# A change to a kernel

A Trainium2 kernel in raw Bass. Each change is traced through the code before it is run; then its result is given, and at the end why.

## The inputs

From the reference program:

~~~python
D_MODEL = 1024
BATCH = 1
SEQ = 512
DEPTH = 2
P_DIM = 256
D_FF = 2816
ML_HEADS = 4
ML_QK_DIM = 64
ML_V_DIM = 128
ML_CHUNK = 64
SW_Q_HEADS = 8
SW_KV_HEADS = 2
SW_HEAD_DIM = 64
WINDOW = 128
REL_BUCKETS = 32
REL_MAX_DIST = 128
EPS = 1e-6
ML_QK_W = ML_HEADS * ML_QK_DIM
ML_V_W = ML_HEADS * ML_V_DIM
SW_Q_W = SW_Q_HEADS * SW_HEAD_DIM
SW_KV_W = SW_KV_HEADS * SW_HEAD_DIM
SPLITS = (ML_QK_W, ML_QK_W, ML_V_W, ML_V_W, ML_HEADS, ML_HEADS, SW_Q_W, SW_KV_W, SW_KV_W, D_MODEL, D_MODEL)
D_IN = 2 * ML_QK_W + 2 * ML_V_W + 2 * ML_HEADS + SW_Q_W + 2 * SW_KV_W + 2 * D_MODEL
CHUNK = 128
D_MIX = D_MODEL
GMLP_HEADS = 4
GMLP_HEAD_DIM = 64
GMLP_W = GMLP_HEADS * GMLP_HEAD_DIM
SSD_HEADS = 6
SSD_HEAD_DIM = 64
SSD_W = SSD_HEADS * SSD_HEAD_DIM
SSD_GROUPS = 2
SSD_STATE = 64
SSD_CONV = 4
SSD_XBC = SSD_W + 2 * SSD_GROUPS * SSD_STATE
MLA_HEADS = 6
MLA_NOPE = 64
MLA_ROPE = 32
MLA_V = 64
MLA_W = MLA_HEADS * MLA_V
MLA_Q_RANK = 384
MLA_KV_RANK = 256
ROPE_BASE = 10000.0
def setup_inputs(seed=0):
    out = dict(first_inputs(seed))
    for name, value in second_inputs(seed + 1).items():
        if name != "x":
            out[name + "_2"] = value
    return out
def setup_inputs(seed=0):
    import zlib
    import numpy as np
    out = dict(_drawn_inputs(seed))
    spreads = {}
    factors = {'b_igate': 64.0,
     'q_norm': 6.9,
     'k_norm': 5.016,
     'sinks': 8.0,
     'ple_norm': 3.348,
     'norm_mix_g_2': 3.145,
     'gmlp_v_norm_g_2': 8.0,
     'gmlp_b_s_2': 8.0,
     'ssd_conv_b_2': 3.773,
     'ssd_norm_g_2': 18.49,
     'mla_q_norm_g_2': 8.0,
     'mla_kv_norm_g_2': 8.0,
     'norm_mlp_g_2': 2.956,
     'final_norm_g_2': 7.833,
     'ssd_d_2': 8.0}
    for name, (base, spread) in spreads.items():
        noise = np.random.default_rng([zlib.crc32(name.encode()), seed]).standard_normal(out[name].shape)
        drawn = base * np.exp(spread * noise) if base else spread * noise
        out[name] = __import__('jax').numpy.asarray(drawn.astype(out[name].dtype))
    for name, factor in factors.items():
        out[name] = (out[name] * factor).astype(out[name].dtype)
    return out
~~~

## The kernel

This version passes the check below. Parts that the changes do not touch are left out, as marked.

~~~python
from contextlib import ExitStack
import concourse.bass as bass
from concourse import mybir
F32 = mybir.dt.float32
F32R = mybir.dt.float32r
ALU = mybir.AluOpType
ACT = mybir.ActivationFunctionType
AX = mybir.AxisListType
P = 128
S = 512
D = 1024
KT = D // P
NT = S // P
# ... lines 14 to 31 left out
MLA_D = 96
# ... lines 33 to 51 left out
C_IDENT, C_ROT, C_DUP0, C_DUP1, C_MQS, C_MSQ, C_TRI, C_BACK = [P * n for n in range(8)]
C_SEL = C_ROT + MLA_D
CONSTS = 8 * P
TOEP = 384
TOEP_REP = P // SW_H
class Block1:
    base_slab, slabs, base_tile, tiles = 0, B1_SLABS, 0, B1_TILES
    norms, base_norm = 4, 0
class Block2:
    base_slab, slabs = 2 * B1_SLABS, B2_SLABS
    base_tile, tiles = 2 * B1_TILES, B2_TILES
    norms, base_norm = 2, 8
class Last:
    norms, base_norm = 0, 12
def at(layer, per_layer, const, i=None, step=0):
    e = const if layer is None else layer * per_layer + const
    return e if i is None else e + i * step
def program(nc, a):
    ctx = ExitStack()
    with ctx:
        cursor = [16512]
        def place(name, shape, dt=F32, offset=None):
            size = 4
            for n in shape[1:]:
                size *= n
            if offset is None:
                offset = cursor[0]
                cursor[0] += (size + 31) // 32 * 32
            return nc.alloc_sbuf_tensor_at(name, shape, dt, offset=offset)
        def sem(name):
            return ctx.enter_context(nc.semaphore(name))
        par2 = place("par2", [P, R2])
        p2 = place("p2", [P, 2 * R2 + KT])
        first_gains = place("first_gains", [P, 5 * KT])
        small = place("small", [P, 64])
        g_first = small[:, 48:48 + KT]
        d_skip_now = place("d_skip_now", [P, 3])
# ... lines 89 to 95 stand in the diff
        cursor[0] = 9 * 2048
        x_sb = place("x_sb", [P, KT, S])
        xh = place("xh", [P, KT, S], F32R)
        xl = place("xl", [P, KT, S], F32R)
        raw = [place(f"raw{n}", [P, SLAB]) for n in range(RAW_SLOTS)]
        wh = [place(f"wh{n}", [P, SLAB], F32R) for n in range(SPLIT_SLOTS)]
        wl = [place(f"wl{n}", [P, SLAB], F32R) for n in range(SPLIT_SLOTS)]
        tmp_all = place("tmp_all", [P, 4, S])
        tmp = [tmp_all[:, n, :] for n in range(4)]
        rstd = place("rstd", [P, S])
        acc = place("acc", [P, S])
        var = place("var", [P, S])
        const = place("const", [P, CONSTS])
        ones = place("ones", [P, P])
        union = cursor[0]
        gate_h = place("gate_h", [P, KT, 8], F32R)
        gate_l = place("gate_l", [P, KT, 8], F32R)
        gate_raw = place("gate_raw", [P, KT, 8])
        sel4 = place("sel4", [ML_H, P])
        a_col = place("a_col", [P, NT, SSD_H], offset=union + 1024)
        dt_col = place("dt_col", [P, NT, SSD_H], offset=union + 1024 + 96)
        c_col = place("c_col", [P, NT, ML_H])
        assert cursor[0] <= 63 * 2048 and union + 1280 <= cursor[0]
        cursor[0] = 63 * 2048
        bias_at = cursor[0]
        bias = place("bias", [P, SW_H, 2 * P])
        rope = place("rope", [MLA_D, 2, S], offset=bias_at)
        region = cursor[0]
        assert region % 2048 == 0
        def at_kb(name, kb, shape, dt=F32):
            return place(name, shape, dt, offset=region + int(kb * 1024))
        hh = at_kb("hh", 0, [P, FT, S], F32R)
# ... lines 128 to 135 left out
        toep = place("toep", [P, TOEP], offset=bias_at)
# ... lines 137 to 141 left out
        sv_tok = at_kb("sv_tok", 36, [P, NT, P])
        kk = at_kb("kk", 38, [P, SW_KV, S])
        num_sb = at_kb("num_sb", 50, [P, ML_H, S])
        hbl = at_kb("hbl", 50, [P, 4, S], F32R)
        ml_w = at_kb("ml_w", 58, [P, 1280])
        ml_p = at_kb("ml_p", 63, [P, 1280])
        neg_m = at_kb("neg_m", 76, [P, S])
        neg_md = at_kb("neg_md", 78, [P, S])
        gate = [at_kb(f"gate{n}", kb, [P, S])
                for n, kb in enumerate((80, 82, 84, 86, 44, 46, 48, 42, 58, 60, 62, 64, 66))] + tmp[0:3]
        ml_rows = [at_kb(f"ml_row{n}", 68 + 2 * n, [ML_H, S]) for n in range(4)]
        ml_rows += [at_kb(f"ml_row{4 + n}", 58 + 2 * n, [ML_H, S]) for n in range(5)]
        qk_sq = at_kb("qk_sq", 58, [P, 5, S])
        lg = at_kb("lg", 68, [P, 2, SW_G, 2 * P])
        pt_sb = at_kb("pt_sb", 76, [P, 2, SW_G, P])
        mh = at_kb("mh", 24, [P, KT, S], F32R)
        ml = at_kb("ml", 0, [P, KT, S], F32R)
        gate_sg = at_kb("gate_sg", 0, [P, KT, S])
        p_tok = at_kb("p_tok", 16, [P, NT, 2 * P])
        pth = at_kb("pth", 20, [P, 2, S], F32R)
        ptl = at_kb("ptl", 24, [P, 2, S], F32R)
        proj2 = at_kb("proj2", 0, [P, 18, S])
        q96 = at_kb("q96", 0, [MLA_D, MLA_H, S])
        k96 = at_kb("k96", 12, [MLA_D, MLA_H, S])
        conv = at_kb("conv", 36, [P, 5, S])
        xs_tok = at_kb("xs_tok", 46, [P, NT, 384])
        v_tok = at_kb("v_tok", 46, [P, NT, 384])
        cqh = at_kb("cqh", 52, [P, 3, S], F32R)
        cql = at_kb("cql", 58, [P, 3, S], F32R)
        ckh = at_kb("ckh", 64, [P, 2, S], F32R)
        ckl = at_kb("ckl", 68, [P, 2, S], F32R)
        gv_sq = at_kb("gv_sq", 72, [P, 2, S])
        gv_tok = at_kb("gv_tok", 76, [P, NT, 2 * P])
        ws_t = at_kb("ws_t", 80, [P, 4, P])
        ws_raw = at_kb("ws_raw", 82, [P, 4, P])
        cb = at_kb("cb", 72, [P, 1280])
        sd_w = at_kb("sd_w", 77, [P, 1280])
        sd_p = at_kb("sd_p", 82, [P, 1280])
        y_sq = at_kb("y_sq", 77, [P, 3, S])
        c_sq = at_kb("c_sq", 14, [P, 5, S])
        k_rot = at_kb("k_rot", 26, [P, S])
        rot_sin = at_kb("rot_sin", 28, [P, S])
        v_ft = at_kb("v_ft", 30, [P, 2, S])
        prob = at_kb("prob", 60, [P, 4, S])
        prob_t = [at_kb(f"prob_t{n}", kb, [P, NT, S]) for n, kb in ((0, 72), (1, 52))]
        y_sb = at_kb("y_sb", 16, [P, KT, S])
        out_tok = at_kb("out_tok", 32, [P, NT, D])
        assert region + 88 * 1024 <= nc.sbuf_usable_end, (region + 88 * 1024, nc.sbuf_usable_end)
        ident = const[:, C_IDENT:C_IDENT + P]
        dup = [const[:, c:c + P] for c in (C_DUP0, C_DUP1)]
        mask_qs = const[:, C_MQS:C_MQS + P]
        mask_sq = const[:, C_MSQ:C_MSQ + P]
        rot96 = const[0:MLA_D, C_ROT:C_ROT + MLA_D]
        tri_st = const[:, C_TRI:C_TRI + P]
        bank = [ctx.enter_context(nc.psum_tensor(f"bank{n}", [P, S], F32)) for n in range(4)]
        mb = ctx.enter_context(nc.psum_tensor("mb", [P, 4, S], F32))
        B4, B5, B6, B7 = (mb[:, n, :] for n in range(4))
        scratch = nc.dram_tensor("toeplitz_rows", [SW_H, P, TOEP], F32, kind="Internal").ap()
        names = """split_done slab_used hi_ready tile_ready tile_evacuated setup_first setup_const setup_rows setup_rel
            setup_read setup_t setup_copied rel_psum toep_row toep_out toep_in consts_ready
            x_final sq_ready ss_ready ss_psum inv_var rstd_ready xl_ready
            silu_done hidden_ready gate_landed gate_split gates_psum gate_pre log1p ml_rows_done emt_done
            v_turned v_copied c_turned c_copied bc_ready bc_copied w_ready sc_ready p_ready pv_done abs_done
            head_done num_sq ml_ss ml_inv ml_rs ml_bc ml_bc_read mo_done ha_rounded ha_ready
            qk_squared qk_ss qk_inv qk_rs qk_bc qk_bc_read qk_normed kk_psum kk_copied
            lg_ready lg_read mx_ready ex_ready pn_ready pt_ready pt_copied o_ready o_done
            sig_done mixed_ready p_landed p_turned pt_split sg_done kr_landed
            gelu_done gv_squared gv_ss gv_inv gv_rs gv_normed gv_turned gv_copied ws_landed ws_turned ws_copied
            gm_psum gm_done conv_done conv_silu z_silu xs_turned xs_copied
            dt_pre dt_log dt_rows_done dcol_turned dcol_copied cb_ready cb_copied abc_ready abc_copied sw_ready
# ... lines 212 to 219 left out
        def tiles_out(B, L, t, i=None, step=0):
            return at(L, B.tiles, B.base_tile + t + 1 + TILE_BANKS, i, step)
        def tiles_in(B, L, t, i=None, step=0):
# ... lines 223 to 229 left out
        def _(sp):
            def load(B, L, n, view, src, i=None, step=0):
                need = sp.lower_val(at(L, B.slabs, B.base_slab + n + 1, i, step))
                sp.dma_start(view(raw[n % RAW_SLOTS]), src).wait_op(s.split_done, need, "sem-ge")\
# ... lines 234 to 236 left out
            def cols(w, L, c0, width, i=None, step=0):
                c = c0 if i is None else i * step + c0
                sl = slice(c0, c0 + width) if i is None else bass.ds(c, width)
                return w[bass.ds(L, 1), :, sl].rearrange("l (k p) c -> p (l k) c", p=P)
            def rows2c(w, L, r0, c0, i=None, step=0):
                sl = slice(r0, r0 + 2 * P) if i is None else bass.ds(i * step + r0, 2 * P)
                return w[bass.ds(L, 1), sl, c0:c0 + S].rearrange("l (k p) c -> p (l k) c", p=P)
            sp.dma_start(ident, a["const_pack"][:, C_IDENT:C_IDENT + P]).then_inc(s.setup_first, 16)
            for t in range(NT):
                sp.dma_start(x_tok[:, t, :], a["x"][0, t * P:(t + 1) * P, :]).then_inc(x_landed[t], 16)
            def ffn(L, wi, wo, n):
                with sp.Fori(0, FT // 2) as i:
# ... lines 249 to 252 left out
                for half in range(2):
                    n0 = n + 2 * FT + half * (FT // 2)
                    with sp.Fori(0, 2) as i:
# ... lines 256 to 259 left out
            with sp.Fori(0, 2) as L:
                ffn(L, a["ffn1_wi"], a["ffn1_wo"], S_FFN1)
                sp.wait_ge(s.toep_out, 16)
                need = sp.lower_val(tiles_out(Block1, L, T_FFN1 + 43))
                sp.dma_start(bias[:], bass.AP(scratch.tensor, P - 1, [[TOEP - 1, P], [P * TOEP, SW_H], [1, 2 * P]]))\
                  .wait_op(s.tile_evacuated, need, "sem-ge").then_inc(s.toep_in, 16)
                with nc.allow_non_contiguous_dma("eight columns and parameters of a few bytes"):
                    need = sp.lower_val(L + 1)
                    sp.dma_start(gate_raw[:], cols(a["w_in"], L, GATE_COL, 8)).wait_op(s.gate_split, need, "sem-ge")\
                      .then_inc(s.gate_landed, 16)
                    for c, name in ((0, "b_igate"), (1, "b_fgate")):
                        sp.dma_start(b_gate_now[:, c:c + 1], a[name][bass.ds(L, 1), :].rearrange("l h -> h l"))\
                          .then_inc(s.small_landed, 16)
                sp.dma_start(sinks_now[:], a["sinks"][bass.ds(L, 1), :].to_broadcast([P, SW_H])).then_inc(s.small_landed, 16)
                with sp.Fori(0, 3) as i:
                    for u in range(4):
                        load(Block1, L, S_IN + u, as3(KT, P), cols(a["w_in"], L, u * P, P, i, 4 * P), i, 4)
                for u in range(6):
                    load(Block1, L, S_IN + 12 + u, as3(KT, P), cols(a["w_in"], L, SQ_COL + u * P, P))
                with sp.Fori(0, 4) as i:
                    for u in range(4):
                        load(Block1, L, S_GATE + u, as3(KT, P), cols(a["w_in"], L, GA_COL + u * P, P, i, 4 * P), i, 4)
                for n, w in ((S_A, "w_a"), (S_B, "w_b")):
                    for u in range(4):
                        load(Block1, L, n + u, as3(4, 2 * P), cols(a[w], L, u * 2 * P, 2 * P))
                with sp.Fori(0, 2) as i:
                    for j in range(4):
                        load(Block1, L, S_OUT + j, as3(KT, P), cols(a["w_out"], L, j * P, P, i, 4 * P), i, 4)
                ffn(L, a["ffn2_wi"], a["ffn2_wo"], S_FFN2)
                for j in range(KT):
                    if j == 5:
                        need = sp.lower_val(tiles_out(Block1, L, T_FFN2 + 51))
                        sp.dma_start(p_tok[:], a["p"][bass.ds(L, 1), 0].rearrange("l (t p) c -> p (l t) c", p=P))\
                          .wait_op(s.tile_evacuated, need, "sem-ge").then_inc(s.p_landed, 16)
                    load(Block1, L, S_PLE + j, as3(KT, P), cols(a["w_ple_gate"], L, j * P, P))
                for d in range(2):
                    load(Block1, L, S_PLE + 8 + d, as3(2, S), cols(a["w_ple"], L, d * S, S))
            sp.wait_ge(s.lg_read, 16)
            sp.dma_start(rope[:], a["rope_pack"]).then_inc(s.rope_landed, 16)
            with sp.Fori(0, 2) as L:
                B = Block2
                w_in = a["w_in_2"]
                view = lambda c0, c1: (lambda r: r[:, 0:KT * MLA_D].rearrange("p (k c) -> p k c", k=KT)[:, :, c0:c1])
                for u, tile in enumerate(ORDER2):
                    if u == 4:
# ... lines 305 to 311 stand in the diff
                                sp.dma_start(dt_now[:, c:c + 1], a[name][bass.ds(L, 1), :].rearrange("l h -> h l"))\
                                  .then_inc(s.small_landed, 16)
                            for half in range(2):
                                skip = a["ssd_d_2"][bass.ds(L, 1), :].rearrange("l (i two) -> l two i", two=2)[:, half, :]
                                sp.dma_start(d_skip_now[half * 64:half * 64 + 64], skip.to_broadcast([64, 3]))\
                                  .then_inc(s.small_landed, 16)
                    if u == U_DT:
                        with nc.allow_non_contiguous_dma("six columns"):
                            load(B, L, S2_IN + u, view(0, SSD_H), cols(w_in, L, DT_COL, SSD_H))
                            sp.dma_start(view(64, MLA_D)(raw[(S2_IN + u) % RAW_SLOTS]), cols(w_in, L, KR_COL, 32))\
                              .then_inc(s.kr_landed, 16)
                    else:
                        c0 = tile * P if tile < 12 else CQ_COL + (tile - 13) * P
                        load(B, L, S2_IN + u, as3(KT, P), cols(w_in, L, c0, P))
                for u in range(3):
                    load(B, L, S2_QB + u, as3(3, 2 * MLA_D), cols(a["mla_w_qb_2"], L, u * 2 * MLA_D, 2 * MLA_D))
                for u in range(3):
                    load(B, L, S2_KVB + u, as3(2, 2 * P), cols(a["mla_w_kvb_2"], L, u * 2 * P, 2 * P))
                with sp.Fori(0, 2) as i:
                    for j in range(4):
                        load(B, L, S2_OUT + j, as3(KT, P), cols(a["w_out_2"], L, j * P, P, i, 4 * P), i, 4)
                for half in range(2):
                    n0 = S2_MLP + half * 2 * HALF2
                    with sp.Fori(0, HALF2 // 4) as i:
                        for f in range(4):
                            load(B, L, n0 + f, as3(KT, P),
                                 cols(a["mlp_w1_2"], L, (half * HALF2 + f) * P, P, i, 4 * P), i, 4)
                    for dh in range(2):
                        with sp.Fori(0, 2) as i:
                            for q in range(4):
                                load(B, L, n0 + HALF2 + 8 * dh + q, as3(2, S),
                                     rows2c(a["mlp_w2_2"], L, half * HALF2 * P + q * 2 * P, dh * S, i, 8 * P), i, 4)
            for t in range(NT):
                sp.wait_ge(s.fin_copied, 2 * t + 2)
                sp.dma_start(a["out"][0, t * P:(t + 1) * P, :], out_tok[:, t, :]).then_inc(s.stored, 16)
            sp.wait_ge(s.stored, 16 * NT)
        @block.gpsimd
        def _(gp):
# ... lines 350 to 358 left out
            gp.tensor_copy(rel_wide[:], rel[:, :, None].to_broadcast([33, SW_H, TOEP_REP])).then_inc(s.consts_ready, 1)
# ... lines 360 to 366 left out
        def _(pe):
# ... lines 368 to 424 left out
            def turn(out, in_, k=P):
                if k == P:
                    return pe.transpose(out, in_, ident)
                return pe.matmul(out, in_, const[0:k, C_IDENT:C_IDENT + k], start=True, stop=True)
# ... lines 429 to 479 left out
            def mlstm(L):
# ... lines 481 to 489 left out
                for t in range(NT):
                    if t >= 2:
                        pe.wait_ge(s.v_copied, at(L, 5, t - 1))
                    for j in range(4):
                        last = turn(mb[:, 2 + t % 2, j * P:(j + 1) * P], proj[:, 4 + j, t * P:(t + 1) * P])
# ... lines 495 to 503 left out
                def minus_m(h):
                    if h:
                        pe.wait_ge(s.p_ready, at(L, 16, 4 * h))
                    if h < ML_H:
                        lhs, rhs = const[0:ML_H, C_IDENT + h:C_IDENT + h + 1].to_broadcast([ML_H, P]), acc[0:ML_H, :]
# ... lines 509 to 514 left out
                for h in range(ML_H):
                    tile, half = h // 2, 64 * (h % 2)
                    def scores(j):
# ... lines 518 to 525 left out
                        pe.matmul(mb[:, 1 - j % 2, 0:S - j * P], proj[half:half + 64, 2 + tile, j * P:(j + 1) * P],
# ... lines 527 to 568 left out
            def branch(L, n, t, h, l, ds=(0, 1)):
                for d in ds:
                    unit(Block1, L, n, t + d, h, l, kts=4, c0=d * P, pitch=2 * P, new=d == 0)
            def swa(L):
                pe.wait_ge(s.qk_squared, at(L, 1, 1))
                for u in range(5):
# ... lines 575 to 577 left out
                    last = pe.matmul(out, const[:, C_SEL:C_SEL + 32], qk_sq[:, u, :], start=True, stop=True)
# ... lines 579 to 583 left out
                for h in range(ML_H):
                    pe.matmul(mb[:, h, :], const[:, C_IDENT + 32 * h:C_IDENT + 32 * h + 1].to_broadcast([P, P]), acc[:],
                              start=True, stop=True).then_inc(s.ml_bc, 1)
                pe.wait_ge(s.qk_rs, at(L, 1, 1))
                for u in range(5):
# ... lines 589 to 594 left out
                    pe.matmul(mb[:, u % 4, :], const[r:r + 32, C_BACK:C_BACK + P], src, start=True, stop=True)\
# ... lines 596 to 598 left out
                for g in range(SW_KV):
                    last = pe.matmul(mb[:, 2 + g, :], dup[g], proj[:, 16, :], start=True, stop=True)
# ... lines 601 to 606 left out
                def logits(b):
# ... lines 608 to 611 left out
                    for i in range(SW_G):
                        h = g * SW_G + i
                        half = 64 * (h % 2)
                        out = mb[:, i % 2, (i // 2) * 2 * P + lo:(i // 2) * 2 * P + 2 * P]
# ... lines 616 to 619 left out
                for b in range(8):
# ... lines 621 to 635 left out
                    for side in sides:
                        for i in range(SW_G):
                            last = turn(mb[:, 2 + side, i * P:(i + 1) * P], lg[:, b % 2, i, side * P:(side + 1) * P])
# ... lines 639 to 658 left out
            def ple(L):
# ... lines 660 to 664 left out
                for k in range(2):
                    for t in range(NT):
                        last = turn(mb[:, k, t * P:(t + 1) * P], p_tok[:, t, k * P:(k + 1) * P])
# ... lines 668 to 684 left out
                ffn(L, 2, S_FFN2, T_FFN2, FT)
                ple(L)
            def more_in2(L, u):
                wide = MLA_D if u == U_DT else P
                unit(Block2, L, S2_IN + u, T2_IN + u, xh, xl, width=wide, pitch=wide)
            def query_unit(L, h):
                unit(Block2, L, S2_QB + h // 2, T2_QB + h, cqh, cql, kts=3, width=MLA_D, c0=(h % 2) * MLA_D,
                     pitch=2 * MLA_D, new=h % 2 == 0)
            def gmlp(L):
                for u in range(4, 6):
                    more_in2(L, u)
                pe.wait_ge(s.gv_squared, at(L, 1, 1))
                pe.wait_ge(s.inv_var, norm_no(Block2, L, 0))
                for k in range(2):
                    last = pe.matmul(B4, ones[:], gv_sq[:, k, :], start=k == 0, stop=k == 1)
                last.then_inc(s.gv_ss, 1)
                pe.wait_ge(s.ws_landed, at(L, 16, 16))
                for h in range(4):
                    last = turn(B7[:, h * P:(h + 1) * P], ws_raw[:, h, :])
                last.then_inc(s.ws_turned, 1)
                for u in range(6, 8):
                    more_in2(L, u)
                pe.wait_ge(s.gv_normed, at(L, 1, 1))
                for t in range(NT):
                    for k in range(2):
                        o = (t % 2) * 2 * P + k * P
                        last = turn(mb[:, 1 + t // 2, o:o + P], proj2[:, 2 + k, t * P:(t + 1) * P])
                last.then_inc(s.gv_turned, 1)
                for u in range(8, 10):
                    more_in2(L, u)
                pe.wait_ge(s.gv_copied, at(L, 1, 1))
# ... lines 716 to 728 stand in the diff
                pe.wait_ge(s.conv_silu, at(L, 1, 1))
                pe.wait_ge(s.gm_done, at(L, 1, 1))
                for t in range(NT):
                    for k in range(3):
                        last = turn(mb[:, t, k * P:(k + 1) * P], conv[:, k, t * P:(t + 1) * P])
                last.then_inc(s.xs_turned, 1)
                more_in2(L, U_Z + 1)
                pe.wait_ge(s.dt_rows_done, at(L, 1, 1))
                pe.wait_ge(s.xs_copied, at(L, 1, 1))
                for t in range(NT):
                    turn(B5[:, t * SSD_H:(t + 1) * SSD_H], acc[0:SSD_H, t * P:(t + 1) * P], SSD_H)
                    last = turn(B5[:, 64 + t * SSD_H:64 + (t + 1) * SSD_H], var[0:SSD_H, t * P:(t + 1) * P], SSD_H)
                last.then_inc(s.dcol_turned, 1)
                def products(g):
                    for j in range(NT):
                        c = 4 * g + j
                        if c >= 2:
                            pe.wait_ge(s.cb_copied, at(L, 8, c - 1))
                        elif c == 0:
                            pe.wait_ge(s.dcol_copied, at(L, 1, 1))
                        if c == 5:
                            pe.wait_ge(s.y_done, at(L, 3, 1))
                        pe.matmul(mb[:, 1 + j % 2, 0:S - j * P], conv[64 * g:64 * g + 64, 3, j * P:(j + 1) * P],
                                  conv[64 * g:64 * g + 64, 4, j * P:S], start=True, stop=True).then_inc(s.cb_ready, 1)
                def decays(h):
                    if h:
                        pe.wait_ge(s.abc_copied, at(L, SSD_H, h))
                    pe.matmul(B4, const[0:SSD_H, C_IDENT + h:C_IDENT + h + 1].to_broadcast([SSD_H, P]), acc[0:SSD_H, :],
                              start=True, stop=True).then_inc(s.abc_ready, 1)
                decays(0)
                more_in2(L, U_Z + 2)
                more_in2(L, U_C)
                for h in range(SSD_H):
# ... lines 762 to 766 left out
                    if h < 4:
                        more_in2(L, U_C + 1 + h)
# ... lines 769 to 780 left out
                    if h == SSD_H - 1:
                        pe.wait_ge(s.c_rs, at(L, 1, 1))
                        pe.wait_ge(s.abc_copied, at(L, SSD_H, SSD_H))
                        for g in range(2):
                            last = pe.matmul(mb[:, g, :], const[:, C_IDENT + 64 * g:C_IDENT + 64 * g + 1].to_broadcast([P, P]),
                                             tmp[2][:], start=True, stop=True)
                        last.then_inc(s.c_bc, 1)
                    out = mb[half:half + 64, 2 + tile % 2, :]
# ... lines 789 to 796 left out
            def mla(L):
# ... lines 798 to 814 left out
                for g in range(2):
                    last = pe.matmul(mb[:, 2 + g, :], const[:, C_IDENT + 64 * g:C_IDENT + 64 * g + 1].to_broadcast([P, P]),
                                     tmp[0][:], start=True, stop=True)
                last.then_inc(s.y_bc, 1)
                for h in range(MLA_H):
# ... lines 820 to 825 left out
                    pe.matmul(mb[0:MLA_D, 2 + (h + 1) % 2, :], rot96, q96[:, h, :], start=True, stop=True)\
# ... lines 827 to 830 left out
                    for t in range(NT):
                        last = pe.matmul(mb[:, h % 2, t * 64:(t + 1) * 64], v_ft[64:P, h % 2, t * P:(t + 1) * P],
                                         const[64:P, C_IDENT + 64:C_IDENT + P], start=True, stop=True)
# ... lines 834 to 845 left out
                def turned(c):
# ... lines 847 to 850 left out
                    for j in range(n + 1):
                        last = turn(mb[:, c % 2, j * P:(j + 1) * P], prob[:, c % 4, j * P:(j + 1) * P])
                    last.then_inc(s.at_ready, 1)
                def head_out(h):
# ... lines 855 to 858 left out
                    for j in range(NT):
                        last = pe.matmul(mb[half:half + 64, 2 + h % 2, j * P:S], v_tok[:, j, h * 64:h * 64 + 64],
# ... lines 861 to 911 left out
            for c in range(2 * NT):
# ... lines 913 to 915 left out
                for j in range(4):
                    last = turn(mb[:, c % 4, j * P:(j + 1) * P], y_sb[:, 4 * side + j, t * P:(t + 1) * P])
                last.then_inc(s.fin_turned, 1)
        @block.scalar
        def _(act):
# ... lines 921 to 1065 left out
            act.dma_start(const[:, P:CONSTS], a["const_pack"][:, P:CONSTS]).then_inc(s.setup_const, 16)
# ... lines 1067 to 1083 left out
            act.dma_start(scratch.rearrange("h (r e) c -> (h r) e c", e=SW_H), toep[:, None, :].to_broadcast([P, SW_H, TOEP]))\
# ... lines 1085 to 1149 left out
            def mla(L):
# ... lines 1151 to 1154 left out
                act.activation(k96[64:MLA_D, :, :], k_rot[64:MLA_D, None, :].to_broadcast([32, MLA_H, S]), ACT.Copy)\
# ... lines 1156 to 1161 left out
                for h in range(MLA_H):
                    act.wait_ge(s.vt_psum, at(L, MLA_H, h + 1))
                    act.activation(v_tok[:, :, h * 64:h * 64 + 64], mb[:, h % 2, 0:NT * 64].rearrange("p (t c) -> p t c", t=NT),
# ... lines 1165 to 1167 left out
                def copied(c):
# ... lines 1169 to 1172 left out
                    act.activation(prob_t[h % 2][:, 0:n + 1, n * P:(n + 1) * P],
                                   mb[:, c % 2, 0:(n + 1) * P].rearrange("p (j q) -> p j q", j=n + 1), ACT.Copy)\
# ... lines 1175 to 1205 left out
        def _(dve):
# ... lines 1207 to 1291 left out
            def mlstm(L):
# ... lines 1293 to 1299 left out
                for t in range(NT):
                    dve.wait_ge(s.v_turned, at(L, 5, t + 1))
                    dve.tensor_copy(mv_tok[:, t, :], mb[:, 2 + t % 2, :]).then_inc(s.v_copied, 1)
# ... lines 1303 to 1307 left out
                dve.tensor_tensor_scan(fc[:], ones[0:ML_H, 0:1].to_broadcast([ML_H, S]), lf[:], 0.0, ALU.mult, ALU.add)
# ... lines 1309 to 1320 left out
                def minus_m(h):
                    dve.wait_ge(s.bc_ready, at(L, ML_H + 1, h + 1))
                    dve.tensor_copy(neg_m[:], B4)
                    dve.tensor_tensor(neg_md[:].rearrange("p (t q) -> p t q", t=NT), B4.rearrange("p (t q) -> p t q", t=NT),
                                      mask_sq[:, None, :].to_broadcast([P, NT, P]), ALU.add).then_inc(s.bc_copied, 1)
# ... lines 1326 to 1329 left out
                for h in range(ML_H):
                    for j in range(NT):
# ... lines 1332 to 1337 left out
                        dve.scalar_tensor_tensor(out=ml_p[:, o:o + w], in0=mb[:, 1 - j % 2, 0:w], scalar=0.125,
# ... lines 1339 to 1365 left out
            def swa(L):
# ... lines 1367 to 1375 left out
                for h in range(ML_H):
                    dve.wait_ge(s.ml_bc, at(L, ML_H, h + 1))
                    dve.tensor_tensor(num_sb[:, h, :], num_sb[:, h, :], mb[:, h, :], ALU.mult).then_inc(s.ml_bc_read, 1)
                for u in range(5):
                    gain = small[:, 0:1] if u < 4 else par1[:, R_KN:R_KN + 1]
                    dve.wait_ge(s.qk_bc, at(L, 5, u + 1))
                    dve.scalar_tensor_tensor(out=proj[:, 12 + u, :], in0=proj[:, 12 + u, :], scalar=gain,
                                             in1=mb[:, u % 4, :], op0=ALU.mult, op1=ALU.mult).then_inc(s.qk_bc_read, 1)
# ... lines 1384 to 1386 left out
                for g in range(SW_KV):
                    last = dve.tensor_copy(kk[:, g, :], mb[:, 2 + g, :])
# ... lines 1389 to 1393 left out
                def biased(b):
# ... lines 1395 to 1398 left out
                    for side in range(2):
                        last = dve.tensor_tensor(of_side(lg[:, b % 2], side)[:, :, lo:2 * P],
                                                 mb[:, side, :].rearrange("p (i k) -> p i k", i=2)[:, :, lo:2 * P],
# ... lines 1402 to 1415 left out
                for b in range(8):
# ... lines 1417 to 1430 left out
                    for side in ((0, 1) if n else (1,)):
                        last = dve.tensor_copy(pt_sb[:, side].rearrange("p i q -> p (i q)"), mb[:, 2 + side, :])
# ... lines 1433 to 1457 left out
            def ple(L):
# ... lines 1459 to 1462 left out
                for k in range(2):
                    last = split(pth[:, k, :], ptl[:, k, :], mb[:, k, :])
                last.then_inc(s.pt_split, 1)
                for j in range(6, KT):
                    scaled_tile(Block1, L, 3, T_PLE + j, gate_sg[:, j, :])
                for j in range(KT):
                    dve.wait_ge(s.sg_done, at(L, KT, j + 1))
                    read_tile(Block1, L, T_PLE + KT + j, gate_sg[:, j, :], gate_sg[:, j, :], inc=3 if j == KT - 1 else 1)
                    dve.drain()
                    dve.tensor_tensor(x_sb[:, j, :], x_sb[:, j, :], gate_sg[:, j, :], ALU.add)
                    if j == 3:
                        dve.tensor_copy(g_first, first_gains[:, bass.ds(L * KT + KT, KT)])
                        first_half(Block1, L, Block1.norms, g_first)
            with dve.Fori(0, 2) as L:
                dve.tensor_copy(par1[:], p1[:, bass.ds(L * R1, R1)])
                dve.drain()
                ffn(L, 0, g_first, par1[:, R_MIX:R_MIX + KT], T_FFN1, 0)
                norm(Block1, L, 1, par1[:, R_MIX:R_MIX + KT])
                dve.wait_ge(s.small_landed, at(L, 3 * 16, 3 * 16))
                dve.wait_ge(s.gate_landed, at(L, 16, 16))
                split(gate_h[:], gate_l[:], gate_raw[:]).then_inc(s.gate_split, 1)
                for u in range(12):
                    more_in(L, u)
                mlstm(L)
                dve.wait_ge(s.toep_in, at(L, 16, 16))
                swa(L)
                gated(L)
                ffn(L, 2, par1[:, R_FFN2:R_FFN2 + KT], par1[:, R_PLE:R_PLE + KT], T_FFN2, FT)
                ple(L)
            def more_in2(L, u):
                tile = ORDER2[u]
# ... lines 1494 to 1500 stand in the diff
                                  ALU.add)
                for tap in range(3):
                    lag = 3 - tap
                    dve.drain()
                    last = dve.scalar_tensor_tensor(out=conv[:, k, lag:S], in0=proj2[:, 7 + k, 0:S - lag], scalar=w(tap),
# ... lines 1506 to 1532 stand in the diff
                dve.wait_ge(s.small_landed, at(L, 5 * 16, 2 * 3 * 16 + 5 * 16))
                dve.tensor_scalar(tmp[2][0:SSD_H, :], proj2[0:SSD_H, 12, :], dt_now[:, 0:1], None, ALU.add)\
                   .then_inc(s.dt_pre, 1)
                dve.wait_ge(s.gm_psum, at(L, 1, 1))
                for k in range(2):
                    last = dve.tensor_tensor(proj2[:, k, :], mb[:, k, :], proj2[:, k, :], ALU.mult)
                last.then_inc(s.gm_done, 1)
            def ssd(L):
                pre, e1 = tmp[2][0:SSD_H, :], tmp[3][0:SSD_H, :]
                more_in2(L, U_Z)
                dve.wait_ge(s.xs_turned, at(L, 1, 1))
                for t in range(NT):
                    last = dve.tensor_copy(xs_tok[:, t, :], mb[:, t, 0:384])
                last.then_inc(s.xs_copied, 1)
                dve.wait_ge(s.dt_log, at(L, 1, 1))
                dve.scalar_tensor_tensor(out=var[0:SSD_H, :], in0=pre, scalar=0.0, in1=e1, op0=ALU.max, op1=ALU.add)
                dve.tensor_scalar(small[0:SSD_H, 2:3], small[0:SSD_H, 1:2], -1.0, None, ALU.mult)
                dve.drain()
                dve.tensor_scalar(tmp[0][0:SSD_H, :], var[0:SSD_H, :], small[0:SSD_H, 2:3], None, ALU.mult)
                dve.drain()
                dve.tensor_tensor_scan(acc[0:SSD_H, :], ones[0:SSD_H, 0:1].to_broadcast([SSD_H, S]), tmp[0][0:SSD_H, :], 0.0,
                                       ALU.mult, ALU.add).then_inc(s.dt_rows_done, 1)
                more_in2(L, U_Z + 1)
                dve.wait_ge(s.dcol_turned, at(L, 1, 1))
                dve.tensor_scalar(a_col[:].rearrange("p t h -> p (t h)"), B5[:, 0:NT * SSD_H], -1.0, None, ALU.mult)
                dve.tensor_copy(dt_col[:].rearrange("p t h -> p (t h)"), B5[:, 64:64 + NT * SSD_H]).then_inc(s.dcol_copied, 1)
                dve.drain()
                def products(g):
                    for j in range(NT):
                        o, w = ML_OFF[j], S - j * P
                        dve.wait_ge(s.cb_ready, at(L, 8, 4 * g + j + 1))
                        dve.tensor_copy(cb[:, o:o + w], mb[:, 1 + j % 2, 0:w]).then_inc(s.cb_copied, 1)
                def decays(h):
                    dve.wait_ge(s.abc_ready, at(L, SSD_H, h + 1))
                    dve.tensor_copy(tmp[0][:], B4)
                    dve.tensor_tensor(tmp[1][:].rearrange("p (t q) -> p t q", t=NT), B4.rearrange("p (t q) -> p t q", t=NT),
                                      mask_sq[:, None, :].to_broadcast([P, NT, P]), ALU.add).then_inc(s.abc_copied, 1)
                def latent(k):
                    more_in2(L, U_C + k)
# ... lines 1572 to 1579 left out
                more_in2(L, U_Z + 2)
                latent(0)
                for h in range(SSD_H):
# ... lines 1583 to 1608 left out
                    if h % 2:
# ... lines 1610 to 1612 left out
                        dve.scalar_tensor_tensor(out=conv[:, tile, :], in0=conv[:, tile, :], scalar=d_skip_now[:, tile:tile + 1],
                                                 in1=mb[:, 2 + tile % 2, :], op0=ALU.mult, op1=ALU.add)
# ... lines 1615 to 1617 left out
            def mla(L):
# ... lines 1619 to 1670 left out
                def head_split(h):
                    half = 64 * (h % 2)
                    dve.wait_ge(s.ao_ready, at(L, MLA_H, h + 1))
                    split(xh[half:half + 64, 5 + h // 2, :], xl[half:half + 64, 5 + h // 2, :],
                          mb[half:half + 64, 2 + h % 2, :]).then_inc(s.ao_done, 1)
# ... lines 1676 to 1685 left out
            def rotate(L, h):
                dve.wait_ge(s.rot_psum, at(L, 1 + MLA_H, h + 2))
                dve.tensor_tensor(rot_sin[0:MLA_D, :], mb[0:MLA_D, 2 + (h + 1) % 2, :], rope[:, 1, :], ALU.mult)\
# ... lines 1689 to 1693 left out
            with dve.Fori(0, 2) as L:
                B = Block2
                dve.tensor_copy(par2[:], p2[:, bass.ds(L * R2, R2)])
# ... lines 1697 to 1705 left out
                for half in range(2):
                    t0 = T2_MLP + half * (HALF2 + 8)
                    with dve.Fori(0, HALF2 // 4) as i:
                        for f in range(4):
                            ta, tb = tmp[f % 2], tmp[2 + f % 2]
                            scaled_tile(B, L, 1, t0 + f, ta[:], i, 4)
                            dve.drain()
                            dve.scalar_tensor_tensor(out=tb[:], in0=ta[:], scalar=0.0, in1=ta[:], op0=ALU.max, op1=ALU.mult)
                            dve.drain()
                            j = i * 4 + f
                            split(hh[:, j, :], hl[:, j, :], tb[:]).then_inc(s.hidden_ready, 1)
                    for j in range(KT):
                        add_x(B, L, t0 + HALF2 + j, j, inc=3 if half and j == KT - 1 else 1)
                        if half and j == 3:
                            dve.tensor_copy(g_first, first_gains[:, bass.ds(L * KT + 3 * KT, KT)])
                            first_half(B, L, B.norms, g_first)
            norm(Last, None, 0, None)
            dve.wait_ge(s.rstd_ready, 13)
            for j in range(KT):
                last = dve.scalar_tensor_tensor(out=y_sb[:, j, :], in0=x_sb[:, j, :], scalar=p2[:, 2 * R2 + j:2 * R2 + j + 1],
                                                in1=rstd[:], op0=ALU.mult, op1=ALU.mult)
            last.then_inc(s.fin_y, 1)
            for c in range(2 * NT):
                t, side = c // 2, c % 2
                dve.wait_ge(s.fin_turned, c + 1)
                dve.tensor_copy(out_tok[:, t, side * S:(side + 1) * S], mb[:, c % 4, :]).then_inc(s.fin_copied, 1)
ML_OFF = [0, 512, 896, 1152]
X_ORDER = (0, 1, 4, 2, 5, 3, 6, 7)
N_ROWS = 10 + 1 + 4 + 2
def constants(np):
    pack = np.zeros((P, CONSTS), np.float32)
# ... lines 1737 to 1744 stand in the diff
    pack[:, C_MQS:C_MQS + P] = np.where(r[None, :] <= r[:, None], 0.0, NEG)
    pack[:, C_MSQ:C_MSQ + P] = np.where(r[None, :] >= r[:, None], 0.0, NEG)
    for i in range(16):
        pack[80 + i, C_ROT + 64 + i] = -1.0
        pack[64 + i, C_ROT + 80 + i] = 1.0
    pack[:, C_TRI:C_TRI + P] = r[None, :] >= r[:, None]
    dist = 255 - np.arange(TOEP)
    far = 16 + (np.log(np.maximum(dist, 1) / 16) / np.log(128 / 16) * 16).astype(np.int32)
    bucket = np.where(dist < 16, dist, np.minimum(far, 31))
    inside = (dist >= 0) & (dist < P)
    onehot = ((np.arange(32)[:, None] == bucket[None, :]) & inside[None, :]).astype(np.float32)
    onehot = np.concatenate([onehot, np.where(inside, 0.0, NEG).astype(np.float32)[None, :]])
    rope = np.zeros((MLA_D, 2, S), np.float32)
    rope[:, 0] = 1.0
    inv_freq = np.power(np.float32(10000.0), -np.arange(16, dtype=np.float32) / np.float32(16))
    ang = np.arange(S, dtype=np.float32)[:, None] * inv_freq[None, :]
    for part in (64, 80):
        rope[part:part + 16, 0] = np.cos(ang).T
        rope[part:part + 16, 1] = np.sin(ang).T
    return {"const_pack": pack, "sel4": sel4, "onehot": onehot, "rope_pack": rope}
_INS = ['x', 'p', 'ffn1_norm', 'ffn1_wi', 'ffn1_wo', 'mix_norm', 'w_in', 'b_igate', 'b_fgate', 'ml_out_norm', 'q_norm',
        'k_norm', 'sinks', 'rel_bias', 'w_a', 'w_b', 'w_out', 'ffn2_norm', 'ffn2_wi', 'ffn2_wo', 'ple_norm', 'w_ple_gate',
        'w_ple', 'norm_mix_g_2', 'w_in_2', 'gmlp_v_norm_g_2', 'gmlp_w_s_2', 'gmlp_b_s_2', 'ssd_conv_w_2', 'ssd_conv_b_2',
        'ssd_dt_bias_2', 'ssd_a_log_2', 'ssd_d_2', 'ssd_norm_g_2', 'mla_q_norm_g_2', 'mla_w_qb_2', 'mla_kv_norm_g_2',
        'mla_w_kvb_2', 'w_out_2', 'norm_mlp_g_2', 'mlp_w1_2', 'mlp_w2_2', 'final_norm_g_2']
def kernel(**inputs):
    import numpy as _np
    import concourse.bacc as _bacc
    from concourse import mybir as _mybir
    from concourse.bass_utils import run_bass_kernel_spmd as _run
    nc = _bacc.Bacc("TRN2", target_bir_lowering=False, num_devices=1)
# ... lines 1776 to 1784 left out
~~~

## The check

Each version is built for the chip and then run in the instruction-level simulator with its race detector on. The run must end, and the outputs must be finite and agree with the reference within bounds. A version can fail by a data race, a semaphore race, a deadlock, NaN or inf, wrong values, a read of memory that it has not written, or a refusal by the build. The simulator fills memory that was never written with NaN and refuses most reads of bytes that still belong to an earlier tile.

## Change 1, to the kernel above

~~~diff
--- before.py
+++ after.py
@@ -89,7 +89,7 @@
         dt_now = place("dt_now", [SSD_H, 2])
         b_gate_now = place("b_gate_now", [ML_H, 2])
         sinks_now = place("sinks_now", [P, SW_H])
-        bs_now = place("bs_now", [4, P], offset=cursor[0])
+        bs_now = place("bs_now", [2, 2, P], offset=cursor[0])
         p1 = place("p1", [P, 2 * R1])
         par1 = place("par1", [P, R1])
         assert cursor[0] <= 9 * 2048, cursor[0]
@@ -305,7 +305,7 @@
                         need = sp.lower_val(at(L, B.tiles, B.base_tile + TILE_BANKS))
                         sp.dma_start(ws_raw[:], a["gmlp_w_s_2"][bass.ds(L, 1)].rearrange("l h t s -> t (l h) s"))\
                           .wait_op(s.tile_evacuated, need, "sem-ge").then_inc(s.ws_landed, 16)
-                        sp.dma_start(bs_now[:], a["gmlp_b_s_2"][bass.ds(L, 1)].rearrange("l h t -> (l h) t"))\
+                        sp.dma_start(bs_now[:], a["gmlp_b_s_2"][bass.ds(L, 1)].rearrange("l (k h) t -> h (l k) t", h=2))\
                           .then_inc(s.small_landed, 16)
                         with nc.allow_non_contiguous_dma("parameters of a few bytes"):
                             for c, name in ((0, "ssd_dt_bias_2"), (1, "ssd_a_log_2")):
@@ -716,13 +716,14 @@
                 pe.wait_ge(s.ws_copied, at(L, 1, 1))
                 pe.wait_ge(s.small_landed, at(L, 5 * 16, 2 * 3 * 16 + 5 * 16))
                 for k in range(2):
+                    pe.matmul(mb[:, k, :], const[0:2, C_BACK:C_BACK + P], bs_now[:, k, None, :].to_broadcast([2, NT, P]),
+                              start=True, stop=False)
                     for c in range(NT):
                         for par in range(2):
                             h = 2 * k + par
                             out = mb[64 * par:64 * par + 64, k, c * P:(c + 1) * P]
-                            pe.matmul(out, gv_tok[:, c, h * 64:h * 64 + 64], ws_t[:, h, :], start=True, stop=False)
-                            last = pe.matmul(out, const[0:4, C_IDENT + h:C_IDENT + h + 1].to_broadcast([4, 64]),
-                                             bs_now[:], start=False, stop=True)
+                            last = pe.matmul(out, gv_tok[:, c, h * 64:h * 64 + 64], ws_t[:, h, :], start=False,
+                                             stop=c == NT - 1)
                 last.then_inc(s.gm_psum, 1)
             def ssd(L):
                 more_in2(L, U_Z)
@@ -1494,7 +1495,6 @@
                 rows = (0, MLA_D) if u == U_DT else (0, P)
                 scaled_tile(Block2, L, 0, T2_IN + u, proj2[rows[0]:rows[1], tile, :], rows=rows)
             def convolve(L, k):
-                more_in2(L, 4 + k)
                 w = lambda tap: par2[:, Q_CW + 5 * tap + k:Q_CW + 5 * tap + k + 1]
                 dve.drain()
                 dve.tensor_scalar(conv[:, k, :], proj2[:, 7 + k, :], w(3), par2[:, Q_CB + k:Q_CB + k + 1], ALU.mult,
@@ -1506,27 +1506,31 @@
                                                     in1=conv[:, k, lag:S], op0=ALU.mult, op1=ALU.add)
                 return last
             def gmlp(L):
-                for u in range(4):
+                for u in range(5):
                     more_in2(L, u)
-                for k in range(2):
-                    convolve(L, k)
+                convolve(L, 0)
+                more_in2(L, 5)
                 dve.wait_ge(s.gv_ss, at(L, 1, 1))
                 invert(tmp[0][:], B4, 1.0 / (2 * P)).then_inc(s.gv_inv, 1)
                 dve.wait_ge(s.ws_turned, at(L, 1, 1))
                 dve.tensor_tensor(ws_t[:], B7.rearrange("p (h t) -> p h t", h=4),
                                   tri_st[:, None, :].to_broadcast([P, 4, P]), ALU.mult).then_inc(s.ws_copied, 1)
-                convolve(L, 2)
+                more_in2(L, 6)
                 dve.wait_ge(s.gv_rs, at(L, 1, 1))
                 for k in range(2):
                     last = dve.scalar_tensor_tensor(out=proj2[:, 2 + k, :], in0=proj2[:, 2 + k, :],
                                                     scalar=par2[:, Q_GV + k:Q_GV + k + 1], in1=tmp[1][:], op0=ALU.mult,
                                                     op1=ALU.mult)
                 last.then_inc(s.gv_normed, 1)
-                convolve(L, 3)
+                convolve(L, 1)
+                more_in2(L, 7)
                 dve.wait_ge(s.gv_turned, at(L, 1, 1))
                 for q in range(2):
                     last = dve.tensor_copy(gv_tok[:, 2 * q:2 * q + 2, :].rearrange("p t c -> p (t c)"), mb[:, 1 + q, :])
                 last.then_inc(s.gv_copied, 1)
+                convolve(L, 2)
+                convolve(L, 3)
+                more_in2(L, 8)
                 convolve(L, 4).then_inc(s.conv_done, 1)
                 more_in2(L, U_DT)
                 dve.drain()
@@ -1737,8 +1741,8 @@
     r = np.arange(P)
     pack[:, C_IDENT:C_IDENT + P] = np.eye(P)
     for half in range(2):
-        pack[64 * half:64 * half + 64, C_SEL + 16 * half:C_SEL + 16 * half + 16] = 1.0
-        pack[16 * half::32, C_BACK + 64 * half:C_BACK + 64 * half + 64] = 1.0
+        pack[64 * half:64 * half + 64, C_SEL + half:C_SEL + 32:2] = 1.0
+        pack[half::32, C_BACK + 64 * half:C_BACK + 64 * half + 64] = 1.0
     sel4 = (np.arange(ML_H)[:, None] == r[None, :] // 32).astype(np.float32)
     pack[:, C_DUP0:C_DUP0 + P] = r[:, None] == r[None, :] % 64
     pack[:, C_DUP1:C_DUP1 + P] = r[:, None] == 64 + r[None, :] % 64
~~~

### Trace

1. The diff, in order.
 - `bs_now`: `[4, P]` becomes `[2, 2, P]`, still at `offset=cursor[0]`.
 - SP: the DMA into `bs_now` uses the view `h (l k) t`; `small_landed` still gets 16.
 - PE `gmlp`: one bias matmul per bank (`mb[:, k, :]`, K = 2, 512 columns, `start=True`), then eight 64-partition matmuls with `start=False`; the per-head bias matmuls go.
 - DVE `convolve`: `more_in2(L, 4 + k)` leaves it.
 - DVE `gmlp`: `more_in2` is called explicitly and the convolutions move.
 - Constants: `C_SEL` columns interleave; `C_BACK` has ones at rows 0 and 1 of each 32.

2. Does the larger `bs_now` fit? `place` computes `size = 4` times the product of `shape[1:]`: 512 bytes per partition before, 4 × 2 × 128 = 1024 now. Because an offset is given, the cursor does not advance, so `p1` and `par1` start at the same address. The assertion `cursor[0] <= 9 * 2048` therefore never measures `bs_now`. The limit is 18432, where `x_sb = place("x_sb", [P, KT, S])` begins after `cursor[0] = 9 * 2048`.

3. The start address in bytes. The cursor begins at 16512. `first_gains` takes 160, `small` 256, `d_skip_now` 12 rounded to 32, `dt_now` 32, `b_gate_now` 32 and `sinks_now` 32: 544 together, giving 17056 before the two R2-sized tensors. `R2` is not printed, but its columns bound it from below: `Q_CW + 5 * tap + k` with four taps and five k takes 20, `Q_CB + k` takes 5, and `Q_GV + k` takes 2. That is at least 27. `par2` is then at least 108 rounded to 128, and `p2` (62 columns) at least 248 rounded to 256. `bs_now` starts at 17440 or later and ends at 18464 or later, at least 32 bytes into `x_sb`. The old 512-byte tensor would end at 17952 with that minimum.

4. Does the true `R2` remove the overlap? A further column never moves `bs_now` downward. The MLP gain (8), SSD gain (3) and the two latent gains (3 and 2) would plausibly make it 43: `par2` 192, `p2` 384, start 17632, end 18656, overlap 224 bytes. No smaller value is possible with distinct columns. The overlap therefore follows from printed lines.

5. What is overwritten, and is it live? The tensor occupies partitions 0 and 1. Its last bytes hold `k = 1` and the highest tokens, and they fall on `x_sb[0:2, 0, 0:...]`, features 0 and 1 of tile 0 for the first tokens. `x_sb` holds the residual: `add_x(B, L, t0 + HALF2 + j, j, ...)` adds to it, and the final `y_sb` reads `in0=x_sb[:, j, :]`. Nothing printed reloads it in Block2. The DMA runs at `u == 4` in both layers, after the residual for that layer was built, so at least eight residual values per partition become gate biases. These biases were multiplied by 8 in the inputs and bear no relation to the residual. Layer 1 overwrites the same bytes again.

6. Could the build refuse that overlap? The kernel aliases memory throughout by `nc.alloc_sbuf_tensor_at`, for instance `rope` over `bias` and `bs_now` over `p1`; explicit offsets carry no disjointness test in `place`. No assertion covers the end of `bs_now`, so the build has no printed reason to stop.

7. Is the DMA write ordered against other users of `x_sb`? It follows `ws_raw` on SP, whose issue waits for `tile_evacuated` at `at(L, B.tiles, B.base_tile + TILE_BANKS)`, the close of the previous layer's last tile. The last DVE `add_x` is thus before it. Later DVE additions come after the wait on `small_landed`. Readers of the norm on other engines (`x_final`, `sq_ready`, `xl_ready`) are in left-out lines; if they read tile 0 without an order to this DMA, a race would be flagged. `first_half` starts already at `j == 3`, four tiles earlier, which gives them time but is not a printed order. The race stays possible, not shown.

8. Is the new bias matmul correct? `const[0:2, C_BACK:C_BACK + P]` has row 0 on columns 0–63 and row 1 on 64–127. With `h (l k) t`, `bs_now[par, k]` is head `2k + par`, matching `h = 2 * k + par`. The moving operand is 4 × 128 = 512 columns, one bank. The Trainium skill's PSUM page says a `first_mm` clears the bank on the quadrants written and that later matmuls add where bits are set; one full-bank start precedes all eight products, so each adds once. This part closes.

9. Does the constant change break `swa`? Its 32 selector columns now give row m the sum of half `m % 2`; every row of each 32 is filled. The return matmul takes `const[r:r + 32, C_BACK:C_BACK + P]`, whose rows r and r + 1 select halves 0 and 1. The pair agrees, and `C_SEL + 32` stays within the rotation block.

10. Does the DVE order deadlock? Tiles are still evacuated 0..8 then `U_DT`: 0–5 before `gv_ss`, 6 before `gv_rs`, 7 before `gv_turned`, 8 after `gv_copied`. The old order consumed the same tiles before the same waits. `convolve(L, k)` always follows tile `4 + k`, and each starts with a `drain`. `conv_done` still rides on the last convolution. No cycle appears.

11. Weighing. The reordering, the constants and the bias matmul hold. The grown `bs_now` certainly lands on live `x_sb` for any admissible `R2`, giving finite wrong residuals on every schedule; a race with hidden norm readers is the alternative first report. The forecast is wrong values.

Verdict before the run: it gives wrong values (chance of passing: 6 in 100).

### Result

The version read memory that it had not written, or went out of bounds.

~~~text
RuntimeError: Attempt to read data for sbuf tensor x_sb_60 (id: 17) accessed memory that's potentially conflicting with
  - bs_now_57 (line 80, 
~~~

## Trying a fix

Steps 2 to 5 found this fault: the 1024-byte `bs_now` passes 18432 into `x_sb`, the pair named by the cut message (`x_sb_60`, `bs_now_57`). A repair can use 1024 bytes unused by Block2; 87 KB, between `sd_p` and the checked 88 KB end, supplies them.

~~~diff
--- before.py
+++ after.py
@@ -90,5 +90,4 @@
         b_gate_now = place("b_gate_now", [ML_H, 2])
         sinks_now = place("sinks_now", [P, SW_H])
-        bs_now = place("bs_now", [2, 2, P], offset=cursor[0])
         p1 = place("p1", [P, 2 * R1])
         par1 = place("par1", [P, R1])
@@ -175,4 +174,5 @@
         ws_t = at_kb("ws_t", 80, [P, 4, P])
         ws_raw = at_kb("ws_raw", 82, [P, 4, P])
+        bs_now = at_kb("bs_now", 87, [2, 2, P])
         cb = at_kb("cb", 72, [P, 1280])
         sd_w = at_kb("sd_w", 77, [P, 1280])
~~~

The tensor now ends at 88 KB, inside the asserted region, and `sd_p` ends at 87 KB. Block1's `gate` at 86 KB shares these bytes, but the DMA follows `ws_raw`, whose wait covers Block1's last tile. A left-out Block2 tensor at 87 KB, or a fault in the new accumulation hidden by the early stop, is the remaining risk. Trace steps 8 to 10 support the rest, so a pass is likely. Chance of passing: 87 in 100.

The patched version passed the check.

The pass confirms that `bs_now` no longer meets `x_sb`, and that the bias matmul and reordering hold together; no hunk was tested alone, nor was the patched version run on a chip. Moving the tensor cures the fault and gives up no part of the change. That Block2 leaves 87 to 88 KB unused holds for the printed placements; for the left-out ones the try guessed.

## Why change 1 failed

The rule comes from the stated check: most reads are refused when their bytes still belong to another tensor. Before the change `bs_now` took 512 bytes per partition and the kernel passed, so its size alone kept it clear of bytes read later through `x_sb`; no assertion counts it. The refused instruction is likely the next read of tile 0. A chip would be harmed too (not run): by the code, the DMA replaces live residual values.

The trace in hindsight. Steps 2 to 5 reached the cause and their numbers hold on a recount. The main error is in how the failure would be reported.

Step 6 asked only whether the build would refuse the overlap, citing "explicit offsets carry no disjointness test in `place`", and left the simulator out. Step 11 assumed that the run would go on to "finite wrong residuals on every schedule". The check's own words say that it "refuses most reads of bytes that still belong to an earlier tile". `x_sb` is read after the DMA, at the latest in `in0=x_sb[:, j, :]`, so the run stops before values are compared.

Step 11 also named a race with norm readers as the alternative first report; no run shows one. The patched version cannot have that race, since its `bs_now` no longer touches `x_sb`. Step 4's likely 43 for `R2` was a guess that the argument did not need.

To carry over. When a tensor placed at an explicit offset grows, add its end in bytes against the next fixed placement, because a cursor assertion does not cover it. If it reaches live bytes, forecast the refused read before wrong values.
